# A change to a kernel

A Trainium2 kernel in raw Bass. Each change is traced through the code before it is run; then its result is given, and at the end why.

## The inputs

From the reference program:

~~~python
D_MODEL = 1024
BATCH = 1
SEQ = 512
DEPTH = 2
HEAD_DIM = 64
N_HEADS = D_MODEL // HEAD_DIM
SB_HEADS = N_HEADS // 2
NSA_HEADS = N_HEADS - SB_HEADS
NSA_KV_GROUPS = 2
FOX_HEADS = N_HEADS
CMP_LEN = 32
CMP_STRIDE = 16
SEL_LEN = 64
SEL_TOP = 16
WINDOW = 512
N_BRANCH = 3
Q_BLOCK = 128
ROPE_THETA = 500000.0
ROT_DIM = HEAD_DIM // 4
D_FF = 256 * ((8 * D_MODEL // 3 + 255) // 256)
CONV_WIDTH = 3
NORM_EPS = 1e-6
N_EVEN = (DEPTH + 1) // 2
N_ODD = DEPTH // 2
SB_W = SB_HEADS * HEAD_DIM
NSA_QW = NSA_HEADS * HEAD_DIM
NSA_KVW = NSA_KV_GROUPS * HEAD_DIM
EVEN_SPLITS = (SB_W, SB_W, SB_W, NSA_QW) + (NSA_KVW,) * 6 + (NSA_HEADS * N_BRANCH,)
EVEN_IN = sum(EVEN_SPLITS)
FOX_W = FOX_HEADS * HEAD_DIM
ODD_SPLITS = (FOX_W, FOX_W, FOX_W, FOX_HEADS)
ODD_IN = sum(ODD_SPLITS)
DEPTH_2 = 1
CTX_LEN = 256
GRID_W = 64
NA_HEADS = 8
NA_WIDTH = NA_HEADS * HEAD_DIM
NA_WIN_ROWS = 8
NA_WIN_COLS = 16
GM_GROUPS = 8
GM_CHUNK = 128
GM_WIDTH = D_MODEL // 2
PEER_HEADS = 8
EPS = 1e-6
def setup_inputs(seed=0):
    out = dict(first_inputs(seed))
    for name, value in second_inputs(seed + 1).items():
        if name != "x":
            out[name + "_2"] = value
    return out
def setup_inputs(seed=0):
    import zlib
    import numpy as np
    out = dict(_drawn_inputs(seed))
    spreads = {}
    factors = {'attn_norm': 2.957,
     'ev_cmp_pos_k': 8.0,
     'ffn_conv_b': 3.838,
     'final_norm': 2.691,
     'ctx_2': 6.579,
     'c_ctx_2': 4.355,
     'ada_b_2': 3.747,
     'norm1_g_2': 8.0,
     'norm2_g_2': 192.842,
     'na_rpb_2': 200.0,
     'gm_ln_g_2': 64.0,
     'gm_bs_2': 34.594,
     'w_proj_a_2': 2.861,
     'final_g_2': 178.181}
    for name, (base, spread) in spreads.items():
        noise = np.random.default_rng([zlib.crc32(name.encode()), seed]).standard_normal(out[name].shape)
        drawn = base * np.exp(spread * noise) if base else spread * noise
        out[name] = jnp.asarray(drawn.astype(out[name].dtype))
    for name, factor in factors.items():
        out[name] = (out[name] * factor).astype(out[name].dtype)
    return out
~~~

## The kernel

This version passes the check below. Parts that the changes do not touch are left out, as marked.

~~~python
import itertools
from contextlib import ExitStack
import numpy as np
import concourse.bass as bass
from concourse import mybir
F32 = mybir.dt.float32
F32R = mybir.dt.float32r
U32 = mybir.dt.uint32
ALU = mybir.AluOpType
ACT = mybir.ActivationFunctionType
AX = mybir.AxisListType
P = 128
D = 1024
KT = D // P
# ... lines 15 to 27 left out
N_ADA = 6 * KT
# ... lines 29 to 32 left out
TD = T - P
# ... lines 34 to 42 left out
for _name, _n in (("attn_norm", 16), ("ffn_norm", 16), ("final_norm", 8), ("norm1", 8), ("norm2", 8),
                  ("final_g", 8), ("conv_w", 2 * 3 * FFT), ("conv_b", 2 * FFT), ("b_f", 1), ("ada_b", N_ADA),
# ... lines 45 to 50 left out
for _name, _n in (("cos", T), ("sin", T), ("cos_cmp", 32), ("sin_cmp", 32), ("perm", P), ("ident", P),
# ... lines 52 to 62 left out
    def next(self, *event):
        self.n += self.step
        if event:
            self.marks[event] = self.n
        return self.sem, self.step
    def mark(self, *event):
        self.marks[event] = self.n
    def here(self):
        return self.sem, self.n
    def at(self, *event):
        return self.sem, self.known[event] if self.known else 1
# ... lines 74 to 78 left out
    def at(self, u):
        name, n = self.known.get(u, ("act_done", 1))
        return self.signals[name].sem, n
def program(nc, io, table):
    top = ExitStack()
    te, ve, sc, gp, sy = nc.tensor, nc.vector, nc.scalar, nc.gpsimd, nc.sync
# ... lines 85 to 92 left out
    def sb(stack, name, shape, dt=F32):
        return stack.enter_context(nc.sbuf_tensor(name, shape, dt))
    bank = [top.enter_context(nc.psum_tensor(f"bank{b}", [P, 512], F32)) for b in range(8)]
    lin = bank[0:2]
# ... lines 97 to 106 left out
    ident = sb(top, "ident", [P, P])
    ones = sb(top, "ones", [P, P])
    mod = sb(top, "mod", [P, N_ADA, 2])
    scaled_g = sb(top, "scaled_g", [P, 3, KT])
    sums = sb(top, "sums", [P, 2 * T])
    acc, nv = sums[:, 0:T], sums[:, T:2 * T]
# ... lines 113 to 115 left out
    def col(name, k=0, n=1):
        return cols[:, COLS[name] + k:COLS[name] + k + n]
    def tabs(name, n):
        return io["tabs"][:, TABS[name]:TABS[name] + n]
# ... lines 120 to 135 left out
    def fetch_weights(U):
        for u in U:
# ... lines 138 to 140 left out
            sy.dma_start(w_raw[s][:, 0:width(u)], io[src][fetched[src]]).then_inc(*w_in[s].next(u))
# ... lines 142 to 151 left out
    def split_hi(u):
        if u < n_units:
# ... lines 154 to 157 left out
            sc.activation(w_hi[s][:, 0:n], w_raw[raw_slot[u]][:, 0:n], ACT.Copy).then_inc(*w_hi_made.next(u))
    def split_lo(u):
        if u < n_units:
            s, n = u % 2, width(u)
            ve.wait_ge(*w_hi_made.at(u))
            ve.tensor_tensor(w_lo[s][:, 0:n], w_raw[raw_slot[u]][:, 0:n], w_hi[s][:, 0:n], ALU.subtract).then_inc(*w_lo_made.next(u))
    def split_lo_pool(u):
        if u < n_units:
            s, n = u % 2, width(u)
            gp.wait_ge(*w_hi_made.at(u))
            gp.tensor_tensor(w_lo[s][:, 0:n], w_raw[raw_slot[u]][:, 0:n], w_hi[s][:, 0:n], ALU.subtract).then_inc(*w_lo_made.next(u))
    def unit(u, groups, ready=None):
# ... lines 170 to 174 left out
        for low in (False, True):
            if low:
                te.wait_ge(*w_lo_made.at(u))
            for out, blocks in groups:
                for k, (w, hi, lo) in enumerate(blocks):
# ... lines 180 to 182 left out
                    for wt, moving in (((wl, hi),) if low else ((wh, hi), (wh, lo))):
                        m = te.matmul(out, wt, moving, start=(not low and k == 0 and moving is hi), stop=(low and k == len(blocks) - 1))
# ... lines 185 to 204 left out
    def loaded(name):
        return signal(name, 16)
    cols_in, ident_in = loaded("cols_in"), loaded("ident_in")
    x_in = [loaded(f"x_in{j}") for j in range(4)]
    def inputs(name, gain):
        sc.dma_start(cols[:, :], io["cols"]).then_inc(*cols_in.next("in"))
        for j in range(4):
            sc.dma_start(x[:, 2 * j:2 * j + 2, :], io["x"][:, 2 * j:2 * j + 2, :]).then_inc(*x_in[j].next("in"))
        sc.dma_start(ident[:, :], tabs("ident", P)).then_inc(*ident_in.next("in"))
# ... lines 214 to 224 left out
        ve.wait_ge(*ident_in.at("in"))
        add_squares_pool(name)
        ended("inputs")
    def parts_scalar(name, k, gain):
        sc.activation(h_hi[:, k, :], x[:, k, :], ACT.Identity, scale=gain(k)).then_inc(*act.next("h hi", name, k))
    def parts_vector(name, k, gain):
        ve.wait_ge(*act.at("h hi", name, k))
        ve.scalar_tensor_tensor(h_lo[:, k, :], x[:, k, :], gain(k), h_hi[:, k, :], ALU.mult, ALU.subtract).then_inc(*dve.next("h", name, k))
# ... lines 233 to 236 left out
    def add_squares_pool(name):
        gp.memset(acc[:, :], 0.0).then_inc(*pool.next())
        for k in range(KT):
            gp.wait_ge(*act.at("square", name, k))
            gp.wait_ge(*pool.here())
            gp.tensor_tensor(acc[:, :], acc[:, :], hf[k % 2][:, :], ALU.add).then_inc(*pool.next("squares", name, k))
# ... lines 243 to 256 left out
    def rstd_scalar(name):
# ... lines 258 to 260 left out
        sc.activation(ny[:, :], t_bank[1][:, :], ACT.Copy).then_inc(*act.next(name, "rstd"))
    def inverse_root(name, v, t, y):
# ... lines 263 to 269 left out
        ve.scalar_tensor_tensor(y, t, 1.5, y, ALU.add, ALU.mult).then_inc(*dve.next(name, "y"))
        ve.wait_ge(*dve.here())
    def diagonal(diag, y, n=TT):
        return ve.tensor_tensor(diag[:, 0:n * P].rearrange("p (j q) -> p j q", q=P), ident[:, :].unsqueeze(1).to_broadcast([P, n, P]),
                                y.unsqueeze(2).to_broadcast([P, n, P]), ALU.mult)
    def rstd_vector(name):
        ve.wait_ge(*pe.at(name, "sum"))
        ve.tensor_scalar(stat[:, 0:4], t_bank[0][:, 0:4], 1.0 / D, EPS, ALU.mult, ALU.add).then_inc(*dve.next())
# ... lines 278 to 290 left out
    def shifted_scalar(name, k, hi, n, shift):
        sc.wait_ge(*dve.at(name, "scaled", k))
        sc.activation(hi[:, k, :], hf[k % 2][:, 0:n], ACT.Identity, bias=shift(k)).then_inc(*act.next(name, "hi", k))
    def shifted_vector(name, src, rows, hi, lo, n, gain, shift):
        for k in range(KT + 1):
# ... lines 296 to 299 left out
            if k:
                ve.wait_ge(*act.at(name, "hi", k - 1))
                ve.scalar_tensor_tensor(lo[:, k - 1, :], hf[(k - 1) % 2][:, 0:n], shift(k - 1), hi[:, k - 1, :], ALU.add, ALU.subtract).then_inc(*dve.next("h", name, k - 1))
# ... lines 303 to 322 left out
    def norm_out(name, before, squares, gain, store):
# ... lines 324 to 327 left out
        def scalar():
# ... lines 329 to 331 left out
            for k in range(1, KT, 2):
                sc.wait_ge(*dve.at(name, "x", k))
                sc.dma_start(io["out"][:, k - 1:k + 1, :], x[:, k - 1:k + 1, :]).then_inc(*store.next("out", k))
# ... lines 335 to 345 left out
    def twin_norm(name, ctx_name, before, squares, cx, hc_hi, hc_lo):
# ... lines 347 to 374 left out
        def scalar():
# ... lines 376 to 380 left out
            sc.activation(ny[:, :], s_bank[1][:, :], ACT.Copy).then_inc(*act.next("final", "rstd"))
# ... lines 382 to 386 left out
        def vector():
            after(ve, before)
            ve.tensor_tensor(both_g, col("final_norm", 0, KT), scaled_g[:, 0, :], ALU.mult).then_inc(*dve.next())
            ve.wait_ge(*pe.at(name, "sum"))
            ve.tensor_scalar(v[:, 0:6], t_bank[0][:, 0:6], 1.0 / D, EPS, ALU.mult, ALU.add).then_inc(*dve.next())
# ... lines 392 to 396 left out
            ve.tensor_scalar(v[:, 6:10], v[:, 6:10], EPS, None, ALU.add).then_inc(*dve.next())
# ... lines 398 to 408 left out
        def gpsimd():
            gp.wait_ge(*act.at("final", "rstd"))
            for k in range(KT):
                gp.wait_ge(*dve.at(name, "scaled", k))
                gp.tensor_scalar(x[:, k, :], x[:, k, :], col("final_norm", k), None, ALU.mult).then_inc(*pool.next())
# ... lines 414 to 428 left out
    def out_vector(name, U, then=None, gain=None, by=None):
        for n, u in enumerate(U):
            split_lo(u + 1)
            ve.wait_ge(*w_used.at(u))
            if by is None:
                ve.tensor_tensor(x[:, n, :], lin[u % 2][:, :], x[:, n, :], ALU.add).then_inc(*dve.next(name, "x", n))
            else:
                ve.scalar_tensor_tensor(x[:, n, :], lin[u % 2][:, :], by(n), x[:, n, :], ALU.mult, ALU.add).then_inc(*dve.next(name, "x", n))
# ... lines 437 to 439 left out
    def out_proj(name, before, hi, lo, then, gain=None, by=None):
        U = take(KT)
        blocks = [(k, hi[:, k, :], lo[:, k, :]) for k in range(KT)]
# ... lines 443 to 458 left out
    def turn(vT, s, tiles):
        for j in range(tiles):
            m = te.transpose(s[:, j * P:(j + 1) * P], vT[:, j * P:(j + 1) * P], ident[:, :])
        return m
    def turned(v_nat, s, tiles):
        return sc.activation(v_nat, s[:, 0:tiles * P].rearrange("p (j d) -> p j d", j=tiles), ACT.Copy)
# ... lines 465 to 480 left out
    def nsa(norm_name, st, o_hi, o_lo):
        names = ("gates", "k_cmp", "v_cmp", "k_sel", "k_win", "v_sel", "v_win")
        U, UQ = dict(zip(names, take(7))), take(4)
# ... lines 484 to 492 left out
        vals = [sb(st, f"v_branch{b}", [P, TT, P]) for b in range(2)]
        raw = sb(st, "nsa_raw", [P, T])
        ta = sb(st, "rope_a", [P, T])
        tb = sb(st, "rope_b", [P, T])
        q = [sb(st, f"nsa_q{s}", [P, T]) for s in range(2)]
# ... lines 498 to 504 stand in the diff
        cw = [sb(first, f"cmp_w{n}", [P, CMP_LEN, DH]) for n in range(2)]
        made = {n: sb(first, f"made_{n}", [24 if n == "gates" else P, T]) for n in names}
        blk = [sb(first, f"cmp_blocks{n}", [P, CMP_LEN, 32]) for n in range(2)]
        k_rows = sb(first, "k_cmp_rows", [32, P])
# ... lines 509 to 516 stand in the diff
        def rope_vector(name, dst, src, n, c, s, scratch):
            ve.wait_ge(*dve.here())
            ve.tensor_tensor(ta[:, 0:n], src, c, ALU.mult).then_inc(*dve.next())
            ve.wait_ge(*pe.at("rope", name))
            ve.tensor_tensor(tb[:, 0:n], scratch, s, ALU.mult).then_inc(*dve.next("rope", name))
            ve.wait_ge(*dve.here())
            ve.tensor_tensor(dst, ta[:, 0:n], tb[:, 0:n], ALU.add).then_inc(*dve.next("roped", name))
        def first_tensor():
# ... lines 525 to 538 left out
            te.wait_ge(*ident_in.at("in"))
            for j in range(TT):
                m = te.transpose(x_bank[:, j * 32:j * 32 + 24], made["gates"][:, j * P:(j + 1) * P], ident[0:24, 0:24])
# ... lines 542 to 547 left out
            te.transpose(x_bank[:, 0:N_CMP], k_rows[0:N_CMP, :], ident[0:N_CMP, 0:N_CMP]).then_inc(*pe.next("turned", "k rows"))
# ... lines 549 to 561 left out
            run(h_unit(UQ[0]))
# ... lines 563 to 565 left out
        def first_scalar():
            sc.dma_start(tab[:, :], io["tabs"][:, TABS["cos"]:TABS["cos"] + 2 * T + 64 + P]).then_inc(*tab_in.next("in"))
            sc.dma_start(neg[:, :], tabs("causal_neg", P)).then_inc(*neg_in.next("in"))
            sc.dma_start(cneg[:, :, :], tabs("cmp_neg", TT * 32).rearrange("p (t c) -> p t c", t=TT)).then_inc(*cneg_in.next("in"))
            for n in range(2):
                sc.dma_start(cw[n][:, :, :], io["cmp_w"][n]).then_inc(*cw_in[n].next("in"))
# ... lines 572 to 577 left out
            sc.activation(silu[:, :, :], col("c", 0, 16).rearrange("p (k c) -> p k c", c=2), ACT.Sigmoid).then_inc(*act.next("sigmoid c"))
# ... lines 579 to 581 left out
            split_hi(UQ[0] + 1)
# ... lines 583 to 586 left out
        def first_vector():
# ... lines 588 to 593 left out
            def blocks(n, name):
                ve.wait_ge(*dve.at("made", name))
                for half in range(2):
                    pe_cols = col("pe_v" if n else "pe_k", 16 * half, 16)
                    ve.tensor_tensor(blk[n][:, 16 * half:16 * half + 16, 0:N_CMP],
                                     made[name][:, 16 * half:16 * half + 496].rearrange("p (c s) -> p s c", s=16),
                                     pe_cols.unsqueeze(2).to_broadcast([P, 16, N_CMP]), ALU.add).then_inc(*dve.next())
# ... lines 601 to 605 left out
            take_made("gates")
            split_lo(U["k_sel"])
            take_made("k_cmp")
            blocks(0, "k_cmp")
            ve.wait_ge(*pe.at("turned", "gates"))
# ... lines 611 to 617 stand in the diff
            for hh in range(2):
                ve.tensor_copy(k_rows[0:N_CMP, head_rows(hh)], o_banks[hh][0:N_CMP, 256:256 + DH]).then_inc(*dve.next("k rows"))
            split_lo(U["v_sel"])
            take_made("k_sel")
            ve.wait_ge(*pe.at("turned", "k rows"))
# ... lines 623 to 632 left out
            split_lo(UQ[0])
            take_made("v_sel")
            rope_vector("k_win", keys[1][:, :], made["k_win"][:, :], T, cos, sin, t_bank[1][:, :])
            split_lo(UQ[1])
            take_made("v_win")
            ve.wait_ge(*w_used.at(UQ[0]))
            scaled(raw[:, :], lin[UQ[0] % 2][:, :]).then_inc(*dve.next("raw", 0))
            bank_of.taken(UQ[0], dve)
            ve.wait_ge(*dve.here())
# ... lines 642 to 667 stand in the diff
            ve.tensor_tensor(mod[:, 12 * p:12 * p + 12, :], lin[UQ[p] % 2][:, 256:280].rearrange("p (n c) -> p n c", c=2), bias,
                             ALU.add).then_inc(*dve.next("mod", p))
            bank_of.taken(UQ[p], dve)
        slots = 4 * TT * 3
        def place(g):
            m, b = divmod(g, 3)
            p, i = divmod(m, TT)
            return m, b, p, i, (N_CMP if b == 0 else (i + 1) * P)
        def tensor():
            query = None
            for g in range(slots + 3):
# ... lines 679 to 683 left out
                if g % 12 == 0 and p < 3:
                    query = h_unit(UQ[p + 1])
                for hh in range(2):
                    rows = head_rows(hh)
                    if g < slots:
# ... lines 689 to 693 left out
                        te.matmul(s_bank[hh][:, 0:w], q[p % 2][rows, i * P:(i + 1) * P], key[rows, 0:w], start=True, stop=True).then_inc(*pe.next("nsa scores", hh, g))
                    if g >= 3:
                        m2, b2, p2, i2, w2 = place(g - 3)
                        te.wait_ge(*dve.at("nsa probs", hh, g - 3))
                        for j in range(0, w2, P):
                            n = min(P, w2 - j)
                            t = te.transpose(t_bank[hh][0:n, j:j + P], Pm[hh][m2 % 2][b2][:, j:j + n], ident[:, :])
# ... lines 701 to 708 stand in the diff
                        te.wait_ge(*dve.at("raw", p + 1))
                        rope_tensor(p + 1, raw[:, :], lin[UQ[p + 1] % 2][:, :])
                if g >= 3:
                    for hh in range(2):
                        rows = head_rows(hh)
                        out = o_banks[p2 % 2][rows, i2 * P:(i2 + 1) * P]
                        te.wait_ge(*act.at("nsa moved", hh, g - 3))
                        if b2 == 0:
                            if i2 == 0 and p2 >= 2:
                                te.wait_ge(*dve.at("nsa out", p2 - 2))
                            t = te.matmul(out, vc[0:N_CMP, rows], PT[hh][0][0:N_CMP, 0, :], start=True, stop=False)
                        else:
# ... lines 721 to 726 stand in the diff
                m, b, p, i, w = place(g)
                if g >= 3:
                    m2, b2, p2, i2, w2 = place(g - 3)
                    for hh in range(2):
                        n = min(P, w2)
                        sc.wait_ge(*pe.at("nsa turned", hh, g - 3))
                        if g >= 6:
                            sc.wait_ge(*pe.at("nsa sums", hh, g - 6))
                        sc.activation(PT[hh][b2][0:n, 0:(w2 + P - 1) // P, :], t_bank[hh][0:n, 0:max(w2, P)].rearrange("p (j q) -> p j q", q=P),
                                      ACT.Copy).then_inc(*act.next("nsa moved", hh, g - 3))
                if g < slots:
                    for hh in range(2):
                        k = 4 * b
                        sc.wait_ge(*dve.at("nsa max", hh, g))
                        if g >= 6:
                            sc.wait_ge(*pe.at("nsa turned", hh, g - 6))
                        sc.activation(Pm[hh][m % 2][b][:, 0:w], s_bank[hh][:, 0:w], ACT.Exp, bias=small[hh][:, k + 1:k + 2], scale=SCALE,
# ... lines 744 to 749 stand in the diff
                    sc.activation(o_hi[:, 4 + p2, :], o_banks[p2 % 2][:, :], ACT.Copy).then_inc(*act.next("nsa out", p2))
        def vector():
            ve.wait_ge(*neg_in.at("in"))
            ve.wait_ge(*cneg_in.at("in"))
            for g in range(slots + 3):
                m, b, p, i, w = place(g)
                if 0 < g <= slots and g % 2 == 0:
                    ada_rows(g // 2 - 1)
                if g < slots:
                    for hh in range(2):
# ... lines 760 to 762 left out
                        ve.tensor_tensor(part, part, cneg[:, i, 0:w] if b == 0 else neg[:, :], ALU.add).then_inc(*dve.next())
# ... lines 764 to 771 left out
                    if p < 3 and g % 12 == 2:
                        split_lo(UQ[p + 1] + 1)
                    if p < 3 and g % 12 == 9:
                        ve.wait_ge(*w_used.at(UQ[p + 1]))
                        ve.wait_ge(*dve.here())
                        scaled(raw[:, :], lin[UQ[p + 1] % 2][:, :]).then_inc(*dve.next("raw", p + 1))
                    if p < 3 and g % 12 == 10:
                        rope_vector(p + 1, q[(p + 1) % 2][:, :], raw[:, :], T, cos, sin, lin[UQ[p + 1] % 2][:, :])
                        bank_of.taken(UQ[p + 1], dve)
                if g and g % 12 == 0:
                    ada_vector(g // 12 - 1)
                if g >= 3 and (g - 3) % 12 == 11:
                    p2 = (g - 3) // 12
                    ve.wait_ge(*act.at("nsa out", p2))
                    ve.tensor_tensor(o_lo[:, 4 + p2, :], o_banks[p2 % 2][:, :], o_hi[:, 4 + p2, :], ALU.subtract).then_inc(*dve.next("nsa out", p2))
            ve.wait_ge(*dve.here())
            for s in range(3):
                chunk, c, name = ((1, 0, "norm1"), (1, 1, "norm1"), (4, 0, "norm2"))[s]
# ... lines 790 to 799 stand in the diff
        ended("nsa projections")
        tensor()
        scalar()
        vector()
        gpsimd()
        ended("nsa")
# ... lines 806 to 833 left out
    def stick(before, st, o_hi, o_lo):
# ... lines 835 to 842 left out
        strict_in, tri_in = loaded("strict_in"), loaded("tri_in")
# ... lines 844 to 848 left out
        def place(m):
            p, n = divmod(m, TT)
            lo = T - (n + 1) * P
            return p, n, slice(lo, T), slice(lo + P, T), slice(lo, lo + P)
        def tensor():
            after(te, before)
            run(pair_tensor(U[0], buffers, "sb", 0))
            for m in range(steps + 1):
# ... lines 857 to 859 left out
                    more = pair_tensor(U[p + 1], buffers, "sb", p + 1) if p < 3 else iter(())
# ... lines 861 to 880 left out
                if m:
                    for hh in range(2):
# ... lines 883 to 890 left out
                        t.then_inc(*pe.next("sb sums", hh, m - 1))
                run(more, 2 if n < TT - 1 else 1 << 30)
        def scalar():
# ... lines 894 to 898 left out
            for m in range(steps + 1):
# ... lines 900 to 922 left out
                if m and n == 0:
                    p2 = p - 1
                    sc.wait_ge(*pe.at("sb sums", 1, m - 1))
                    sc.activation(o_hi[:, p2, :], o_bank[:, :], ACT.Copy).then_inc(*act.next("sb out", p2))
        def vector():
            after(ve, before)
            run(pair_vector(U[0], buffers, 0, "sb", 0))
            for m in range(steps + 1):
# ... lines 931 to 933 left out
                for hh in range(2):
                    if m:
# ... lines 936 to 938 left out
                        ve.tensor_tensor(l2[:, w2], t_bank[hh][:, w2], l2[:, w2], ALU.add).then_inc(*dve.next("sb sum", hh, m - 1))
                for hh in range(2):
                    if m < steps:
                        ve.wait_ge(*act.at("sb abs", hh, m))
                        if m >= 2:
                            ve.wait_ge(*pe.at("sb sums", hh, m - 2))
                        ve.tensor_scalar(ls[hh][m % 2][:, w], s_bank[hh][:, w], SCALE, 0.0, ALU.mult, ALU.min).then_inc(*dve.next("sb min", hh, m))
                run(more, 1)
                if m < steps:
                    for hh in range(2):
# ... lines 949 to 951 left out
                        ve.tensor_tensor(l[:, w], l[:, w], tt[hh][:, w], ALU.subtract).then_inc(*dve.next("sb less", hh, m))
# ... lines 953 to 955 left out
                        ve.scalar_tensor_tensor(kk[:, w], s_bank[hh][:, w], -SCALE, l[:, w], ALU.mult, ALU.add).then_inc(*dve.next("sb keep", hh, m))
                run(more, 1 if n < TT - 1 else 1 << 30)
                if m and n == 0:
                    p2 = p - 1
                    ve.wait_ge(*act.at("sb out", p2))
                    ve.tensor_tensor(o_lo[:, p2, :], o_bank[:, :], o_hi[:, p2, :], ALU.subtract).then_inc(*dve.next("sb out", p2))
        def gpsimd():
            after(gp, before)
            gp.wait_ge(*strict_in.at("in"))
            for m in range(steps + 1):
                p, n, w, behind, diag = place(m)
                old = (m - 1) % 2
                for hh in range(2):
                    if m:
                        p2, n2, w2, behind2, diag2 = place(m - 1)
                        gp.wait_ge(*pe.at("sb after", hh, m - 1))
                        if n2:
                            gp.tensor_copy(rest[hh][:, diag2], lk[hh][old][:, diag2]).then_inc(*pool.next())
                            gp.tensor_tensor(rest[hh][:, behind2], rest[hh][:, behind2], lk[hh][old][:, behind2], ALU.add).then_inc(*pool.next("sb rest", hh, m - 1))
# ... lines 975 to 989 left out
    def ffn(layer, norm_name, before, st, then, gain=None):
# ... lines 991 to 1008 left out
        def scalar():
            for half, (U, V) in enumerate(halves):
                for f in range(FFH):
# ... lines 1012 to 1019 left out
                    bias = col("conv_b", layer * FFT + half * FFH + f)
                    sc.wait_ge(*dve.at(name, "conv", half, f))
                    sc.activation(cv[1][:, :], cv[0][:, :], ACT.Silu, bias=bias).then_inc(*act.next(name, "silu", half, f))
                    sc.wait_ge(*dve.at(name, "gated", half, f))
                    sc.activation(g_hi[:, f, :], gf[:, :], ACT.Copy).then_inc(*act.next(name, "g hi", half, f))
# ... lines 1025 to 1028 left out
                else:
                    for n, u in enumerate(V):
# ... lines 1031 to 1036 left out
                        sc.activation(hf[1][:, :], x[:, n, :], ACT.Square, scale=col("final_norm", n)).then_inc(*act.next("twin square", n))
        def vector():
            for half, (U, V) in enumerate(halves):
                for f in range(FFH):
                    ua, ub = U[2 * f], U[2 * f + 1]
                    tap = [col("conv_w", (layer * 3 + n) * FFT + half * FFH + f) for n in range(3)]
# ... lines 1043 to 1058 left out
                    ve.scalar_tensor_tensor(cv[1][:, :], a_in[:, 1:T + 1], tap[1], cv[0][:, :], ALU.mult, ALU.add).then_inc(*dve.next())
                    ve.wait_ge(*dve.here())
                    ve.scalar_tensor_tensor(cv[0][:, :], a_in[:, 2:T + 2], tap[2], cv[1][:, :], ALU.mult, ALU.add).then_inc(*dve.next(name, "conv", half, f))
# ... lines 1062 to 1064 left out
                    ve.wait_ge(*act.at(name, "silu", half, f))
                    ve.wait_ge(*dve.here())
                    ve.tensor_tensor(gf[:, :], bn[:, :], cv[1][:, :], ALU.mult).then_inc(*dve.next(name, "gated", half, f))
                    ve.wait_ge(*act.at(name, "g hi", half, f))
                    ve.tensor_tensor(g_lo[:, f, :], gf[:, :], g_hi[:, f, :], ALU.subtract).then_inc(*dve.next(name, "g", half, f))
# ... lines 1070 to 1073 left out
        def gpsimd():
# ... lines 1075 to 1082 left out
            for k in range(KT):
                gp.wait_ge(*act.at("square", then, k))
                gp.wait_ge(*pool.here())
                gp.tensor_tensor(acc[:, :], acc[:, :], hf[0][:, :], ALU.add).then_inc(*pool.next("squares", then, k))
                gp.wait_ge(*act.at("twin square", k))
                gp.tensor_tensor(nv[:, :], nv[:, :], hf[1][:, :], ALU.add).then_inc(*pool.next("twin squares", k))
# ... lines 1089 to 1093 left out
    def fox(norm_name, before, st, o_hi, o_lo):
# ... lines 1095 to 1102 left out
        neg_in = loaded("fx_neg_in")
# ... lines 1104 to 1111 left out
        def tensor():
# ... lines 1113 to 1117 left out
            for m in range(steps + 1):
                p, i = divmod(m, TT)
# ... lines 1120 to 1135 left out
                for hh in range(2):
                    if m:
                        p2, i2 = divmod(m - 1, TT)
                        was = Pm[hh][(m - 1) % 2]
                        te.wait_ge(*dve.at("fx probs", hh, m - 1))
                        for j in range(i2 + 1):
                            t = te.transpose(t_bank[hh][:, j * P:(j + 1) * P], was[:, j * P:(j + 1) * P], ident[:, :])
                        t.then_inc(*pe.next("fx turned", hh, m - 1))
                run(more, 2)
                for hh in range(2):
                    rows = head_rows(hh)
                    if m:
# ... lines 1148 to 1153 left out
                        t.then_inc(*pe.next("fx sums", hh, m - 1))
                run(more, 3 if i < TT - 1 else 1 << 30)
        def scalar():
# ... lines 1157 to 1164 left out
            sc.activation(t1[:, :], z[:, :], ACT.Abs, bias=col("b_f")).then_inc(*act.next("fx abs"))
# ... lines 1166 to 1173 left out
            for m in range(steps + 1):
                p, i = divmod(m, TT)
# ... lines 1176 to 1178 left out
                if m:
                    p2, i2 = divmod(m - 1, TT)
                    for hh in range(2):
                        sc.wait_ge(*pe.at("fx turned", hh, m - 1))
                        sc.activation(PT[hh][(m - 1) % 2][:, 0:i2 + 1, :], t_bank[hh][:, 0:(i2 + 1) * P].rearrange("p (j q) -> p j q", q=P),
                                      ACT.Copy).then_inc(*act.next("fx moved", hh, m - 1))
# ... lines 1185 to 1192 left out
                if m and i == 0:
                    sc.wait_ge(*pe.at("fx sums", 1, m - 1))
                    sc.activation(o_hi[:, p2, :], o_banks[p2 % 2][:, :], ACT.Copy).then_inc(*act.next("fx out", p2))
        def vector():
# ... lines 1197 to 1210 left out
            ve.tensor_scalar(z[:, :], z[:, :], col("b_f"), 0.0, ALU.add, ALU.min).then_inc(*dve.next())
            ve.wait_ge(*act.at("fx log"))
            ve.wait_ge(*dve.here())
            ve.tensor_tensor(z[:, :], z[:, :], t1[:, :], ALU.subtract).then_inc(*dve.next())
# ... lines 1215 to 1217 left out
            ve.tensor_tensor_scan(cum[:, :], t1[:, :], z[:, :], 0.0, ALU.mult, ALU.add).then_inc(*dve.next())
# ... lines 1219 to 1228 left out
            for m in range(steps + 1):
                p, i = divmod(m, TT)
# ... lines 1231 to 1233 left out
                if m < steps:
                    for hh in range(2):
                        rows, S, c = head_rows(hh), s_bank[hh], 4 * (m % 2)
                        if i == 0:
# ... lines 1238 to 1240 left out
                            ve.tensor_scalar(row[p % 2][rows, :], cum[rows, :], ident[rows, hh * DH + h:hh * DH + h + 1], None, ALU.mult).then_inc(*dve.next("fx row", hh, p))
                        ve.wait_ge(*pe.at("fx scores", hh, m))
                        ve.tensor_tensor(S[:, i * P:(i + 1) * P], S[:, i * P:(i + 1) * P], neg[:, :], ALU.add).then_inc(*dve.next())
# ... lines 1244 to 1252 left out
                if m and i == 0:
                    p2 = p - 1
                    ve.wait_ge(*act.at("fx out", p2))
                    ve.tensor_tensor(o_lo[:, p2, :], o_banks[p2 % 2][:, :], o_hi[:, p2, :], ALU.subtract).then_inc(*dve.next("fx out", p2))
# ... lines 1257 to 1260 left out
    def neighbour(norm_name, before, st, y_hi, y_lo, hc_hi, hc_lo):
# ... lines 1262 to 1271 left out
        win_in = loaded("win_in")
        bias_in = [loaded(f"na_bias_in{s}") for s in range(2)]
# ... lines 1274 to 1292 left out
        def pair_scalar_ctx(p):
# ... lines 1294 to 1296 left out
            sc.dma_start(bias[s][:, :, :], io["bias"][p].rearrange("p (d c) -> p d c", c=DH)).then_inc(*bias_in[s].next(p))
            for n, dst in enumerate((q[s], k[s], vT)):
# ... lines 1299 to 1304 left out
                sc.activation(dst[:, 0:T], lin[u % 2][:, :], ACT.Copy).then_inc(*act.next("na", "qkv"[n], p))
                if n:
                    sc.activation(dst[:, T:NK], x_bank[:, (n - 1) * CTX:n * CTX], ACT.Copy).then_inc(*act.next("na ctx", n, p))
# ... lines 1308 to 1315 left out
        def pair_vector_ctx(p):
# ... lines 1317 to 1323 left out
            ve.tensor_tensor(bias[s][:, :, :], bias[s][:, :, :], win[:, :].unsqueeze(1).to_broadcast([P, 28, DH]), ALU.add).then_inc(*dve.next("na bias", p))
            ve.wait_ge(*dve.here())
        def tensor():
            run(pair_tensor_ctx(0))
            for m in range(steps + 1):
                p, i = divmod(m, TT)
# ... lines 1330 to 1343 left out
                if m:
                    p2, i2 = divmod(m - 1, TT)
                    for hh in range(2):
# ... lines 1347 to 1351 left out
                        for j in range(TT):
                            te.transpose(t_bank[hh][:, j * P:(j + 1) * P], was[:, j * P:(j + 1) * P], ident[:, :])
                        for j in range(CTT):
                            t = te.transpose(s_bank[hh][:, j * P:(j + 1) * P], was[:, T + j * P:T + (j + 1) * P], ident[:, :])
                        t.then_inc(*pe.next("na turned", hh, m - 1))
                    run(more, 4)
                    for hh in range(2):
# ... lines 1359 to 1364 left out
                        t.then_inc(*pe.next("na sums", hh, m - 1))
                run(more, 4 if i < TT - 1 else 1 << 30)
        def scalar():
# ... lines 1368 to 1371 left out
            for m in range(steps + 1):
                p, i = divmod(m, TT)
                if i == 0:
                    more = pair_scalar_ctx(p + 1) if p < 3 else iter(())
                if m < steps:
                    for hh in range(2):
# ... lines 1378 to 1380 left out
                        sc.activation(Pm[hh][m % 2][:, T:NK], t_bank[hh][:, 0:CTX], ACT.Copy, scale=SCALE).then_inc(*act.next("na ctx scores", hh, m))
                run(more, 1)
                if m:
                    for hh in range(2):
                        sc.wait_ge(*pe.at("na turned", hh, m - 1))
                        if m >= 2:
                            sc.wait_ge(*pe.at("na sums", hh, m - 2))
                        sc.activation(PT[hh][:, 0:TT, :], t_bank[hh][:, :].rearrange("p (j q) -> p j q", q=P), ACT.Copy).then_inc(*act.next())
                        sc.activation(PT[hh][:, TT:NKT, :], s_bank[hh][:, 0:CTX].rearrange("p (j q) -> p j q", q=P), ACT.Copy).then_inc(*act.next("na moved", hh, m - 1))
# ... lines 1390 to 1396 left out
                if m and i == 0:
                    p2 = p - 1
                    sc.wait_ge(*pe.at("na sums", 1, m - 1))
                    sc.activation(y_hi[:, p2, :], o_bank[:, :], ACT.Copy).then_inc(*act.next("na out", p2))
        def vector():
# ... lines 1402 to 1404 left out
            for m in range(steps + 1):
                p, i = divmod(m, TT)
                if i == 0:
                    more = pair_vector_ctx(p + 1) if p < 3 else iter(())
                if m < steps:
                    for hh in range(2):
# ... lines 1411 to 1414 left out
                        ve.scalar_tensor_tensor(scores[:, 0:T], s_bank[hh][:, :], SCALE, bias[p % 2][:, e0:e0 + 8, :].rearrange("p d c -> p (d c)"),
                                                ALU.mult, ALU.add).then_inc(*dve.next("na scores", hh, m))
# ... lines 1417 to 1428 left out
                if m and i == 0:
                    p2 = p - 1
                    ve.wait_ge(*act.at("na out", p2))
                    ve.tensor_tensor(y_lo[:, p2, :], o_bank[:, :], y_hi[:, p2, :], ALU.subtract).then_inc(*dve.next("na out", p2))
# ... lines 1433 to 1436 left out
    def gating(before, st, y_hi, y_lo):
# ... lines 1438 to 1445 left out
        ws_in, bs_in = loaded("ws_in"), loaded("bs_in")
# ... lines 1447 to 1451 left out
        def tensor():
# ... lines 1453 to 1462 left out
            for n in range(TT):
                if n >= 2:
                    te.wait_ge(*act.at("vn", n - 2))
                for k in range(CT):
                    m = te.transpose(t_bank[n % 2][:, k * P:(k + 1) * P], gv[:, k, n * P:(n + 1) * P], ident[:, :])
# ... lines 1468 to 1479 left out
        def scalar():
            after(sc, before)
            sc.dma_start(wsT[:, :, :], io["ws"]).then_inc(*ws_in.next("in"))
            sc.dma_start(bs[:, :, :], io["bs"]).then_inc(*bs_in.next("in"))
# ... lines 1484 to 1509 left out
            for n in range(TT):
                sc.wait_ge(*pe.at("gv turned", n))
                sc.activation(vn[:, n, :], t_bank[n % 2][:, :], ACT.Copy).then_inc(*act.next("vn", n))
            for k in range(CT):
                sc.wait_ge(*dve.at("gm mixed", k))
                sc.activation(y_hi[:, k, :], mix[k % 2][:, :], ACT.Copy).then_inc(*act.next("gm hi", k))
        def vector():
# ... lines 1517 to 1523 left out
            for k in range(CT):
                ve.tensor_tensor(gv[:, k, :], gv[:, k, :], mean[:, :], ALU.subtract).then_inc(*dve.next("gm centred", k))
# ... lines 1526 to 1528 left out
            ve.tensor_scalar(nv[:, :], bank[3][:, :], 1.0 / (CT * P), EPS, ALU.mult, ALU.add).then_inc(*dve.next())
            inverse_root("gm", nv[:, :], acc[:, :], ny[:, :])
            for k in range(CT):
                ve.scalar_tensor_tensor(gv[:, k, :], gv[:, k, :], col("ln_g", k), ny[:, :], ALU.mult, ALU.mult).then_inc(*dve.next())
# ... lines 1533 to 1536 left out
            for k in range(CT):
                t = mix[k % 2]
                ve.wait_ge(*pe.at("mixed", k))
                ve.tensor_tensor(t[:, :].rearrange("p (n q) -> p n q", n=TT), s_bank[k % 2][:, :].rearrange("p (n q) -> p n q", n=TT),
                                 bs[:, k, :].unsqueeze(1).to_broadcast([P, TT, P]), ALU.add).then_inc(*dve.next("gm biased", k))
                ve.wait_ge(*dve.here())
                ve.tensor_tensor(t[:, :], t[:, :], gu[:, k, :], ALU.mult).then_inc(*dve.next("gm mixed", k))
                ve.wait_ge(*act.at("gm hi", k))
                ve.tensor_tensor(y_lo[:, k, :], t[:, :], y_hi[:, k, :], ALU.subtract).then_inc(*dve.next("gm", k))
# ... lines 1546 to 1549 left out
    def merge(before, st, a_hi, a_lo, b_hi, b_lo, m_hi, m_lo):
# ... lines 1551 to 1563 left out
        def scalar():
            after(sc, before)
            sc.preload_act_table_set("sigmoid_and_others")
            for n, (ua, ub, uc) in enumerate(U):
# ... lines 1568 to 1576 left out
                sc.activation(m_hi[:, n, :], mm[:, :], ACT.Copy).then_inc(*act.next("m hi", n))
# ... lines 1578 to 1761 left out
                ve.tensor_reduce(r[:, 2, :], o3[1], AX.X, ALU.add).then_inc(*dve.next("slots", i))
# ... lines 1763 to 1936 left out
        e_parts = [[sb(st, f"e_{n}{b}", [P, KT, TD], F32R) for n in ("hi", "lo")] for b in range(2)]
# ... lines 1938 to 2169 left out
    with ExitStack() as st:
        o_hi = sb(st, "o_hi", [P, KT, T], F32R)
        o_lo = sb(st, "o_lo", [P, KT, T], F32R)
# ... lines 2173 to 2179 left out
    with ExitStack() as st:
        o_hi = sb(st, "fo_hi", [P, KT, T], F32R)
        o_lo = sb(st, "fo_lo", [P, KT, T], F32R)
# ... lines 2183 to 2209 left out
    with ExitStack() as st:
# ... lines 2211 to 2214 left out
        slots = [sb(s1, n, [P, TD]) for n in ("gT", "iT", "jT", "less_g", "less_i")]
# ... lines 2216 to 2277 left out
def layout(a):
# ... lines 2279 to 2289 left out
    rows = [wo[0:512]] + [wo[512 + h * DH:512 + (h + 1) * DH] for p in range(4) for h in (p, p + 4)]
# ... lines 2291 to 2316 left out
    rows = {"u_rows": a["peer_u_2"][0].reshape(-1, D), "v_rows": a["peer_v_2"][0].reshape(-1, D)}
    ada = a["ada_w_2"][0].reshape(KT, P, -1, 256).transpose(2, 1, 0, 3)
# ... lines 2319 to 2352 left out
def build(nc, shapes, table):
    io = {n: nc.dram_tensor(f"in_{n}", v, F32, kind="ExternalInput").ap() for n, v in shapes.items()}
    io["out"] = nc.dram_tensor("out_y", (P, KT, T), F32, kind="ExternalOutput").ap()
# ... lines 2356 to 2368 left out
~~~

## The check

Each version is built for the chip and then run in the instruction-level simulator with its race detector on. The run must end, and the outputs must be finite and agree with the reference within bounds. A version can fail by a data race, a semaphore race, a deadlock, NaN or inf, wrong values, a read of memory that it has not written, or a refusal by the build. The simulator fills memory that was never written with NaN and refuses most reads of bytes that still belong to an earlier tile.

## Change 1, to the kernel above

~~~diff
--- before.py
+++ after.py
@@ -498,7 +498,9 @@
         widths = (32, T, T)
         small = [sb(st, f"nsa_small{hh}", [P, 12]) for hh in range(2)]
         silu = sb(st, "silu_c", [P, KT, 2])
-        ada_in = [loaded(f"ada_in{b}") for b in range(2)]
+        silu4 = sb(st, "silu_parts", [P, KT, 4], F32R)
+        fold = sb(st, "ada_fold", [4, 2])
+        ada_in = [loaded(f"ada_in{b}") for b in range(4)]
         tab_in, neg_in, cneg_in = loaded("rope_in"), loaded("nsa_neg_in"), loaded("cmp_neg_in")
         cw_in = [loaded(f"cmp_w_in{n}") for n in range(2)]
         first = ExitStack()
@@ -509,8 +511,9 @@
         k_cols = sb(first, "k_cmp_cols", [P, 32])
         first.close()
         Pm = [[[sb(st, f"nsa_p{hh}{m}{b}", [P, w]) for b, w in enumerate(widths)] for m in range(2)] for hh in range(2)]
-        ada_w = [sb(st, f"ada_w{b}", [P, KT, 256]) for b in range(2)]
-        rows_of = [sb(st, f"ada_rows{b}", [2, 256]) for b in range(2)]
+        ada_w = [sb(st, f"ada_w{b}", [P, 4, 256]) for b in range(4)]
+        rows_of = [sb(st, f"ada_rows{b}", [4, 256]) for b in range(2)]
+        ada_hi, ada_lo = [[o[:, 2 * b:2 * b + 2, :].rearrange("p u (c n) -> p (u c) n", n=256) for b in range(2)] for o in (o_hi, o_lo)]
         PT = [[sb(st, f"nsa_pt{hh}{b}", [P, (w + P - 1) // P, P]) for b, w in enumerate(widths)] for hh in range(2)]
         def rope_tensor(name, src, scratch):
             te.matmul(scratch, perm, src, start=True, stop=True).then_inc(*pe.next("rope", name))
@@ -611,7 +614,13 @@
             ve.tensor_copy(gates[:, :, :], x_bank[:, 0:P].rearrange("p (j c) -> p j c", j=TT)[:, :, 0:24]).then_inc(*dve.next("gates"))
             split_lo(U["k_win"])
             ve.wait_ge(*act.at("sigmoid c"))
-            ve.tensor_tensor(silu[:, :, :], silu[:, :, :], col("c", 0, 16).rearrange("p (k c) -> p k c", c=2), ALU.mult).then_inc(*dve.next("silu"))
+            ve.tensor_tensor(silu[:, :, :], silu[:, :, :], col("c", 0, 16).rearrange("p (k c) -> p k c", c=2), ALU.mult).then_inc(*dve.next())
+            ve.wait_ge(*dve.here())
+            ve.tensor_copy(silu4[:, :, 0:2], silu[:, :, :]).then_inc(*dve.next())
+            ve.wait_ge(*dve.here())
+            ve.tensor_tensor(silu4[:, :, 2:4], silu[:, :, :], silu4[:, :, 0:2], ALU.subtract).then_inc(*dve.next())
+            ve.wait_ge(*ident_in.at("in"))
+            ve.tensor_tensor(fold[:, :], ident[0:4, 0:2], ident[0:4, 2:4], ALU.add).then_inc(*dve.next("silu"))
             take_made("v_cmp")
             blocks(1, "v_cmp")
             ve.wait_ge(*pe.at("compressed", "k_cmp"))
@@ -642,26 +651,36 @@
             rope_vector(0, q[0][:, :], raw[:, :], T, cos, sin, t_bank[0][:, :])
         def ada_tensor(g):
             k, half = divmod(g, 2)
-            sums = lin[UQ[k // 6] % 2][0:2, 0:256]
-            if half == 0:
-                te.wait_ge(*ada_in[k % 2].at(k))
-                if k % 6:
-                    te.wait_ge(*dve.at("ada rows", k - 1))
-            for c in range(4 * half, 4 * half + 4):
-                m = te.matmul(sums, silu[:, c, :], ada_w[k % 2][:, c, :], start=(c == 0), stop=(c == KT - 1))
-            if half:
-                m.then_inc(*pe.next("ada", k))
+            sums = lin[UQ[k // 6] % 2][0:4, 0:256]
+            if half == 0 and k % 6:
+                te.wait_ge(*dve.at("ada rows", k - 1))
+            te.wait_ge(*act.at("ada hi", g))
+            for c in range(4):
+                te.matmul(sums, silu4[:, 4 * half + c, :], ada_hi[g % 2][:, c, :], start=(half == 0 and c == 0), stop=False)
+            te.wait_ge(*pool.at("ada lo", g))
+            for c in range(4):
+                m = te.matmul(sums, silu4[:, 4 * half + c, :], ada_lo[g % 2][:, c, :], start=False, stop=(half == 1 and c == 3))
+            m.then_inc(*pe.next("ada", g))
+        def ada_scalar(g):
+            if g < slots:
+                sc.wait_ge(*ada_in[g % 4].at(g))
+                if g >= 2:
+                    sc.wait_ge(*pe.at("ada", g - 2))
+                sc.activation(ada_hi[g % 2], ada_w[g % 4][:, :, :], ACT.Copy).then_inc(*act.next("ada hi", g))
+        def ada_pool(g):
+            gp.wait_ge(*act.at("ada hi", g))
+            gp.tensor_tensor(ada_lo[g % 2], ada_w[g % 4][:, :, :], ada_hi[g % 2], ALU.subtract).then_inc(*pool.next("ada lo", g))
         def ada_turn(k):
             te.wait_ge(*dve.at("ada rows", k))
             at = 256 + 4 * (k % 6)
             for n in range(2):
-                m = te.matmul(lin[UQ[k // 6] % 2][:, at + 2 * n:at + 2 * n + 2], rows_of[k % 2][:, n * P:(n + 1) * P], ident[0:2, 0:2], start=True, stop=True)
+                m = te.matmul(lin[UQ[k // 6] % 2][:, at + 2 * n:at + 2 * n + 2], rows_of[k % 2][:, n * P:(n + 1) * P], fold[:, :], start=True, stop=True)
             m.then_inc(*pe.next("ada turned", k))
         def ada_rows(k):
-            ve.wait_ge(*pe.at("ada", k))
+            ve.wait_ge(*pe.at("ada", 2 * k + 1))
             if k >= 2:
                 ve.wait_ge(*pe.at("ada turned", k - 2))
-            ve.tensor_copy(rows_of[k % 2][:, :], lin[UQ[k // 6] % 2][0:2, 0:256]).then_inc(*dve.next("ada rows", k))
+            ve.tensor_copy(rows_of[k % 2][:, :], lin[UQ[k // 6] % 2][0:4, 0:256]).then_inc(*dve.next("ada rows", k))
         def ada_vector(p):
             ve.wait_ge(*pe.at("ada turned", 6 * p + 5))
             bias = col("ada_b", 12 * p, 12).unsqueeze(2).to_broadcast([P, 12, 2])
@@ -701,8 +720,6 @@
                         t.then_inc(*pe.next("nsa turned", hh, g - 3))
                 if 0 < g <= slots and g % 2 == 0:
                     ada_turn(g // 2 - 1)
-                if g < slots:
-                    ada_tensor(g)
                 if g < slots and p < 3:
                     run(query, 1)
                     if g % 12 == 10:
@@ -721,6 +738,8 @@
                             for j in range(i2 + 1):
                                 t = te.matmul(out, vals[b2 - 1][:, j, rows], PT[hh][b2][:, j, :], start=False, stop=(b2 == 2 and j == i2))
                         t.then_inc(*pe.next("nsa sums", hh, g - 3))
+                for n in ((), (0,), (1, 2))[g] if g < 3 else (g,) if g < slots else ():
+                    ada_tensor(n)
         def scalar():
             after(sc, "nsa projections")
             for g in range(slots + 3):
@@ -744,6 +763,8 @@
                                       accum_out=small[hh][:, k + 2:k + 3]).then_inc(*act.next("nsa exp", hh, g))
                     if p < 3 and g % 12 == 1:
                         split_hi(UQ[p + 1] + 1)
+                for n in range(2) if g == 0 else (g + 1,):
+                    ada_scalar(n)
                 if g >= 3 and (g - 3) % 12 == 11:
                     p2 = (g - 3) // 12
                     sc.wait_ge(*pe.at("nsa sums", 1, g - 3))
@@ -790,10 +811,16 @@
                 ve.scalar_tensor_tensor(scaled_g[:, s, :], mod[:, chunk * KT:(chunk + 1) * KT, c], 1.0, col(name, 0, KT), ALU.add, ALU.mult).then_inc(*dve.next("scaled_g"))
         def gpsimd():
             after(gp, "nsa projections")
-            for k in range(N_ADA // 2):
-                if k >= 2:
-                    gp.wait_ge(*pe.at("ada", k - 2))
-                gp.dma_start(ada_w[k % 2][:, :, :], io["ada_w"][k]).then_inc(*ada_in[k % 2].next(k))
+            def ada_fetch(g):
+                if g < slots:
+                    k, half = divmod(g, 2)
+                    gp.dma_start(ada_w[g % 4][:, :, :], io["ada_w"][k].rearrange("p k n -> p (k n)")[:, 1024 * half:1024 * half + 1024]).then_inc(*ada_in[g % 4].next(g))
+            for g in range(4):
+                ada_fetch(g)
+            for g in range(slots):
+                ada_pool(g)
+                gp.wait_ge(*pool.here())
+                ada_fetch(g + 4)
         first_tensor()
         first_scalar()
         first_vector()
~~~

### Trace

1. Hunks in order.
- Hunk 1: adds `silu4` [128, 8, 4] F32R and `fold` [4, 2]; `ada_in` goes from 2 to 4 semaphores.
- Hunk 2: `ada_w` becomes four tiles [P, 4, 256], `rows_of` becomes [4, 256], and `ada_hi`/`ada_lo` are views on `o_hi`/`o_lo` rows 0 to 3.
- Hunk 3: builds `silu4` and `fold`; the "silu" mark moves to the last write.
- Hunk 4: `ada_tensor` works per half g, split hi/lo; `ada_scalar` and `ada_pool` are new; `ada_turn` uses `fold`; `ada_rows` waits on `pe.at("ada", 2 * k + 1)`.
- Hunk 5: removes the `ada_tensor(g)` call in the middle of the tensor loop.
- Hunk 6: calls `ada_tensor(n)` at the end of the iteration.
- Hunk 7: calls `ada_scalar`.
- Hunk 8: the gpsimd loop fetches halves and subtracts.

2. Space. `ada_w` was 2 x 8 x 256 x 4 = 16384 bytes per partition and is now 4 x 4 x 256 x 4 = 16384. `rows_of` stays at 1024 bytes each in the free dimension. New are 128 bytes of `silu4` and 8 of `fold`. Growth is small and the full total cannot be formed from the printed lines.

3. Views. `o_hi[:, 2 * b:2 * b + 2, :]` is 2 rows of 512, contiguous. Splitting each row into c = 2, n = 256 and merging (u c) gives 4 groups at a stride of 256, which is [128, 4, 256]. For b = 0 rows 0 and 1 are used, for b = 1 rows 2 and 3. The attention result goes to `o_hi[:, 4 + p2, :]`, rows 4 to 7. Do the two overlap? No. `stick` writes rows 0 to 3, and its `after(te, before)` lines suggest an order behind "nsa", though the call itself is left out.

4. Arithmetic. `silu4` columns 0:2 hold the high part, 2:4 the remainder. With lhsT [128, 4] and moving [128, 256], the output is [4, 256], matching `lin[...][0:4, 0:256]`. Rows 0 and 1 are high silu times (hi + lo) weights, rows 2 and 3 the low silu. `fold` = `ident[0:4, 0:2] + ident[0:4, 2:4]` has ones at (0,0), (1,1), (2,0), (3,1), so the turn adds row 0 to 2 and row 1 to 3. The result [128, 2] is the wanted one. `fold` reads `ident` after `ve.wait_ge(*ident_in.at("in"))`, and both reads of `silu4` on DVE follow a wait on `dve.here()`. The values are right if the order is right.

5. Operands. GpSimd touches `ada_w`, `ada_hi` and `ada_lo`, all in SBUF, so the rule that GpSimd cannot reach PSUM is kept. The DMA source is [128, 1024] and the destination [128, 4, 256]: equal element counts, different ranks. Other loads rearrange their source to the destination's rank, such as `cneg`. Whether the builder accepts unequal ranks is not shown; it remains a small build risk.

6. Buffer reuse on the new pipeline. For g = 2, ACT writes `ada_hi[0]` after `pe.at("ada", 0)`. Pool writes `ada_lo[0]` after `act.at("ada hi", 2)`, which itself lies behind PE "ada" 0, so the overwrite of both is ordered. The refill of `ada_w[0]` by `ada_fetch(4)` follows `gp.wait_ge(*pool.here())` after `ada_pool(0)`, which followed ACT's read. Each of the four `ada_in` semaphores has one DMA in flight: slot 0's next fetch comes only after its last was waited on by ACT. These orders hold.

7. PSUM bits. `ada_turn` uses start=True in the same bank, columns 256 and up, and the Trainium skill's PSUM page says such a matmul clears the bits of the whole bank in the written quadrants. Can it fall between the two halves of a group? For even g from 4 on, `ada_turn(g // 2 - 1)` is at the head of iteration g, and the halves 2k and 2k + 1 are issued at the ends of iterations 2k and 2k + 1. At g = 4: turn(1), then half 4 at the end; g = 5: half 5; g = 6: turn(2). No turn separates halves 4 and 5. The first trips use a different list and need their own walk.

8. First trips of the tensor queue. The list is `((), (0,), (1, 2))[g] if g < 3`.
- g = 0: scores 0; `0 < g` is false, no turn; at the end nothing.
- g = 1: scores 1; odd, no turn; at the end `ada_tensor(0)`.
- g = 2: scores 2; then `if 0 < g <= slots and g % 2 == 0: ada_turn(g // 2 - 1)` gives `ada_turn(0)`; only at the end come `ada_tensor(1)` and `ada_tensor(2)`.

What does `ada_turn(0)` need? Its first line is `te.wait_ge(*dve.at("ada rows", 0))`. That mark is raised by `ada_rows(0)`, whose first line is now `ve.wait_ge(*pe.at("ada", 1))`. The "ada" 1 mark is raised by `m.then_inc(*pe.next("ada", g))` in `ada_tensor(1)`, which stands behind `ada_turn(0)` on the same tensor queue.

9. Is there any escape? The `pe` signal counts upward with each `next`, so the value for ("ada", 1) is above every value issued before it. PE is held at the wait in `ada_turn(0)`, before the increments for `ada_tensor(1)`. The wait is an instruction in the engine's own stream, and only LDWEIGHTS may be pulled ahead of matmuls. DVE is held at g = 2, since `ada_rows(g // 2 - 1)` opens that iteration. No other engine increments `pe` or emits "ada rows". The removed call in the middle of iteration 1 used to issue half 1 before iteration 2 began; the late call at g = 1 now issues only half 0.

10. Remaining queues. ACT at g = 1 runs `ada_scalar(2)`, waiting for "ada" 0, which is issued at the end of tensor trip 1: fine. At g = 2 its softmax part needs `dve.at("nsa max", hh, 2)`, which sits behind the held `ada_rows(0)`. Pool converts halves 0, 1 and 2, then waits for ACT's half 3 conversion. Both stop as well. From g = 4 the schedule would be consistent: turn(1) needs half 3, issued at the end of g = 3. That trip is never reached.

11. Weighing. The cycle PE `ada_turn(0)` → DVE `ada_rows(0)` → PE `ada_tensor(1)` does not depend on timing and is certain on every schedule. Buffers, shapes and arithmetic closed elsewhere. The only earlier competitor is a build refusal over the DMA ranks, which is possible but unshown. The forecast is a hang in iteration 2 of the branch loop.

Verdict before the run: it deadlocks (chance of passing: 3 in 100).

### Result

The version deadlocked.

~~~text
DeadlockException: Deadlock detected!
simulate(): machine quiescent with 52 timeline(s) still parked — deadlock:
  core 0 I-2157: parked on SemWait { wait: SyncWait { sync_type: semaphore, id: 101, ant_name: Some("dve_done"), wait_mode: sem_ge_imm, wait_value: Some(78), wait_reg: None }, receive_overhead_ns: 8 }
  core 0 I-2910: parked on SemWait { wait: SyncWait { sync_type: semaphore, id: 100, ant_name: Some("pe_done"), wait_mode: sem_ge_imm, wait_value: Some(21), wait_reg: None }, receive_overhead_ns: 7 }
[cut]
~~~

## Trying a fix

Steps 8 and 9 found this cycle. `dve_done` 78 (I-2157) is likely the scalar queue's wait for "nsa max" 0, 2, which sits behind the held `ada_rows(0)`, and `pe_done` 21 (I-2910) the vector queue's wait for "ada" 1; left-out increments prevent an exact count. Half 1 must precede `ada_turn(0)`, so trip 1 issues it.

~~~diff
--- before.py
+++ after.py
@@ -739,5 +739,5 @@
                                 t = te.matmul(out, vals[b2 - 1][:, j, rows], PT[hh][b2][:, j, :], start=False, stop=(b2 == 2 and j == i2))
                         t.then_inc(*pe.next("nsa sums", hh, g - 3))
-                for n in ((), (0,), (1, 2))[g] if g < 3 else (g,) if g < slots else ():
+                for n in ((), (0, 1), (2,))[g] if g < 3 else (g,) if g < slots else ():
                     ada_tensor(n)
         def scalar():
~~~

Half 1 now precedes `ada_turn(0)`. ACT converts halves 0 and 1 in trip 0, and Pool needs only those conversions, so PE can finish trip 1. Half 2 follows `ada_turn(0)`, and its conversion waits only for "ada" 0. No turn splits a pair of halves, and no tile or increment is added. The remaining risk is a race or wrong value hidden by the early stop, with left-out lines in the order around `silu4` and `o_hi`; it looks modest. Chance of passing: 88 in 100.

The patched version passed the check.

The pass confirms that issuing half 1 in trip 1 cures the deadlock; the patched version was not run on a chip. It gives up half 1's extra trip of lag, and the rest of the change stands. Issuing `ada_turn(0)` between halves 1 and 2 at the end of trip 2 would also break the cycle. The forecast's "its conversion waits only for "ada" 0" is false: `ada_scalar(2)` also waits on `ada_in[2]`. Both matches of a wait to its mark remain guesses over left-out lines.

## Why change 1 failed

The rule comes from the code: a wait must not stand ahead, on its own queue, of the instruction on which its increment depends. The original kernel was protected because its mid-iteration `ada_tensor(g)` issued half 1 within g = 1.

A chip would hang too (not run): the Trainium skill's page on debugging hangs lists unsatisfiable semaphore waits as a cause, and its TensorE page keeps MATMULs in program order.

The trace in hindsight. Step 8 decided it, by walking g = 0 to 2 by hand, and step 9 closed the escape. Two details are misstated, without effect on the verdict. Step 4 speaks of both reads of `silu4` on DVE, but only the subtract reads it; the copy reads `silu`. Step 7 puts `ada_turn` at the head of iteration g, but it stands mid-iteration, behind the score matmuls and the transposes. The doubt in step 5 about unequal DMA ranks is settled for this builder, since the failing version was built and simulated, and the patched version with the same DMA passed. Step 3's order of `stick` behind "nsa" rested on a left-out call. Step 2's space total could not be formed; the build accepted it. The runs showed no second fault.

To carry over. When a software pipeline is given a new lag with special first trips, list each engine's issue order for those trips and follow every wait to its increment, checking that the increment does not sit behind a dependent wait on the same queue.
